# A change to a kernel

A Trainium2 kernel in raw Bass. Each change is traced through the code before it is run; then its result is given, and at the end why.

## The inputs

From the reference program:

~~~python
D_MODEL = 1024
BATCH = 1
SEQ = 512
DEPTH = 1
DEC_BATCH = 1
DEC_SEQ = 1024
PAST_LEN = 128
HEAD_DIM = 64
N_Q_A = 8
N_KV_A = 2
GROUP_A = N_Q_A // N_KV_A
N_HEADS_B = 8
WIDTH_A = N_Q_A * HEAD_DIM
WIDTH_B = N_HEADS_B * HEAD_DIM
MIX_WIDTH = WIDTH_A + WIDTH_B
KV_WIDTH_A = N_KV_A * HEAD_DIM
IN_PROJ_WIDTH = WIDTH_A + 2 * KV_WIDTH_A + 3 * WIDTH_B
Q_BLOCK = 128
GRID_W = 64
ROPE_AXIS_DIM = HEAD_DIM // 2
ROPE_THETA = 10000.0
NA_KH = 8
NA_KW = 16
D_FF = 2816
CONV_W = 3
PLE_DIM = 256
EPS = 1e-6
kernel_name = "hymba_gqa_natten_convffn_ple_encoder"
_drawn_inputs = setup_inputs
def setup_inputs(seed: int = 0) -> dict:
    key = jax.random.key(seed)
    ks = jax.random.split(key, 24)
    f32 = jnp.float32
    def nrm(k, shape, scale):
        return jax.random.normal(k, shape, f32) * scale
    def gain(k, shape):
        return 1.0 + 0.05 * jax.random.normal(k, shape, f32)
    return {
        "x_prompt": nrm(ks[0], (BATCH, SEQ, D_MODEL), 1.0),
        "x_sample": nrm(ks[1], (DEC_BATCH, DEC_SEQ, D_MODEL), 1.0),
        "p_prompt": nrm(ks[2], (DEPTH, BATCH, SEQ, PLE_DIM), 1.0),
        "p_sample": nrm(ks[3], (DEPTH, DEC_BATCH, DEC_SEQ, PLE_DIM), 1.0),
        "attn_norm": gain(ks[4], (DEPTH, D_MODEL)),
        "w_in": nrm(ks[5], (DEPTH, D_MODEL, IN_PROJ_WIDTH), D_MODEL ** -0.5),
        "q_norm_a": gain(ks[6], (DEPTH, HEAD_DIM)),
        "k_norm_a": gain(ks[7], (DEPTH, HEAD_DIM)),
        "rpb_b": nrm(ks[8], (DEPTH, N_HEADS_B, 2 * NA_KH - 1, 2 * NA_KW - 1), 0.1),
        "out_norm_a": gain(ks[9], (DEPTH, WIDTH_A)),
        "out_norm_b": gain(ks[10], (DEPTH, WIDTH_B)),
        "w_out": nrm(ks[11], (DEPTH, MIX_WIDTH, D_MODEL), MIX_WIDTH ** -0.5),
        "ffn_norm": gain(ks[12], (DEPTH, D_MODEL)),
        "w_up": nrm(ks[13], (DEPTH, D_MODEL, 2 * D_FF), D_MODEL ** -0.5),
        "conv_w": nrm(ks[14], (DEPTH, CONV_W, 2 * D_FF), CONV_W ** -0.5),
        "conv_b": nrm(ks[15], (DEPTH, 2 * D_FF), 0.02),
        "w_down": nrm(ks[16], (DEPTH, D_FF, D_MODEL), D_FF ** -0.5),
        "ple_norm": gain(ks[17], (DEPTH, D_MODEL)),
        "w_ple_gate": nrm(ks[18], (DEPTH, D_MODEL, D_MODEL), D_MODEL ** -0.5),
        "w_ple": nrm(ks[19], (DEPTH, PLE_DIM, D_MODEL), PLE_DIM ** -0.5),
        "final_norm": gain(ks[20], (D_MODEL,)),
    }
def setup_inputs(seed=0):
    import zlib
    import numpy as np
    out = dict(_drawn_inputs(seed))
    spreads = {}
    factors = {'conv_b': 4.965, 'ple_norm': 21.724}
    for name, (base, spread) in spreads.items():
        noise = np.random.default_rng([zlib.crc32(name.encode()), seed]).standard_normal(out[name].shape)
        drawn = base * np.exp(spread * noise) if base else spread * noise
        out[name] = __import__('jax').numpy.asarray(drawn.astype(out[name].dtype))
    for name, factor in factors.items():
        out[name] = (out[name] * factor).astype(out[name].dtype)
    return out
~~~

## The kernel

This version passes the check below. Parts that the changes do not touch are left out, as marked.

~~~python
from contextlib import ExitStack
import numpy as np
import concourse.bass as bass
from concourse import mybir
F32 = mybir.dt.float32
F32R = mybir.dt.float32r
ALU = mybir.AluOpType
ACT = mybir.ActivationFunctionType
AXX = mybir.AxisListType.X
P = 128
D = 1024
KT = D // P
TP, TS = 512, 1024
T = TP + TS
GT = 512
G = T // GT
DH = 64
NPAIR_A, NPAIR_B = 4, 4
NPAIR = NPAIR_A + NPAIR_B
# ... lines 20 to 23 left out
GRID = 64
NA_KH, NA_KW = 8, 16
RPB_R, RPB_C = 2 * NA_KH - 1, 2 * NA_KW - 1
NEG = 2.0 ** 100
QSCALE = 1.0 / np.sqrt(DH)
N_IN = 18
# ... lines 30 to 36 left out
NA_TILES = 5
ITEMS = 24
def item(m):
    s, n = divmod(m, 12)
    g, t = divmod(n, 4)
    return s, g, t, 3 * s + g
NA_ROWS, NA_COLS, VROWS = 8, 16, 4
NA_WIDE = P // VROWS
NA_LEFT = [min(max(NA_COLS * t - NA_KW // 2, 0), GRID - NA_WIDE) for t in range(GRID // NA_COLS)]
BLOCK_KEYS = VROWS * GRID
VBLOCKS = T // BLOCK_KEYS
KEY_BLOCKS = [(0, 2), (2, 3), (3, 3)]
TAB_BLOCK0 = [1, 1, 0]
TAB_ROWS, TAB_COLS = 4 * VROWS, NA_WIDE + NA_COLS
RPB_PADDED = (NA_ROWS + TAB_ROWS - 1, NA_COLS + TAB_COLS - 1)
def table_col(t):
    return NA_LEFT[t] - NA_COLS * t + NA_COLS
def window(kind, m):
    _, g, t, _ = item(m)
    if kind == "A":
        return (0, TP) if g == 0 else (TP, TS)
    block, n = KEY_BLOCKS[g]
# ... lines 59 to 67 stand in the diff
        def sem(name):
            return ctx.enter_context(nc.semaphore(name))
        base = ((nc.sbuf_base + 31) // 32) * 32
        KB = 1024
        class Region:
            def __init__(self, at):
                self.at = at
            def __call__(self, name, shape, dt=F32):
                h = nc.alloc_sbuf_tensor_at(name, [P] + list(shape), dt, offset=self.at)
                self.at += ((int(np.prod(shape)) * 4 + 31) // 32) * 32
# ... lines 78 to 88 left out
        rsum = c("rsum", [ITEMS])
        nmax = c("nmax", [ITEMS])
        rinv = c("rinv", [2, 4])
        ident = c("ident", [P])
        squares0 = c.at
# ... lines 94 to 96 left out
        gate_t = nc.alloc_sbuf_tensor_at("gate_t", [P, GT], F32, offset=squares0)
        assert c.at <= squares0 + 2 * KB, (c.at, squares0)
        B0 = squares0 + 2 * KB
# ... lines 100 to 105 left out
        H0 = c.at
        H = c("H", [KT, T])
        X0 = c.at
        END = nc.sbuf_usable_end
        def over(name, t, shape, dt=F32R, plus=0):
            return nc.alloc_sbuf_tensor_at(name, [P] + list(shape), dt, offset=t + plus)
        c = Region(H0)
        rstd = c("rstd", [T])
        slots = [c.at, c.at + 6 * KB]
# ... lines 115 to 117 left out
        late = c.at
# ... lines 119 to 121 left out
        oq, oql, oqh = over("oq", late, [T], F32), over("oql", late, [T]), over("oqh", late, [T], F32R, 6 * KB)
        qsq = over("qsq", late, [2, GT], F32, 12 * KB)
        mask_in, mask_r = over("mask_in", late, [T], F32, 16 * KB), over("mask_r", late, [T], F32R, 16 * KB)
        assert c.at == X0
# ... lines 126 to 131 left out
        obh = c("obh", [T], F32R)
        qs = c("qs", [G, GT])
        accx = c("accx", [2, GT])
        assert c.at <= END
        c = Region(late)
        QA0, KHA0, KLA0 = (c(name, [T]) for name in ("QA0", "KHA0", "KLA0"))
        c = Region(B0)
# ... lines 139 to 151 stand in the diff
        TR = c("TR", [TAB_ROWS, TAB_COLS])
        assert c.at <= H0 - 24 * KB, (c.at, H0)
        c = Region(X0)
        vraw = c("vraw", [T])
        acc_o = [c("acc_a", [T]), c("acc_b", [T])]
        sqo = c("sqo", [GT])
# ... lines 158 to 164 stand in the diff
        c = Region(X0 + 18 * KB)
        to = c("to", [2, 2, GT])
        sqh = c("sqh", [2, GT])
        assert c.at <= END
        c = Region(X0 + 6 * KB)
        u = c("u", [T])
# ... lines 171 to 174 left out
        assert c.at <= END, (c.at, END)
        c = Region(X0 + 6 * KB)
        acc_h = c("acc_h", [T])
        acc_g = nc.alloc_sbuf_tensor_at("acc_g", [P, 2, GT], F32, offset=X0 + 6 * KB)
        sqe = [gate_t, nc.alloc_sbuf_tensor_at("sqe", [P, GT], F32, offset=X0 + 10 * KB)]
        PH0 = nc.alloc_sbuf_tensor_at("PH0", [P, T], F32R, offset=X0 + 12 * KB)
        PL0 = nc.alloc_sbuf_tensor_at("PL0", [P, T], F32R, offset=X0 + 18 * KB)
        PH1 = nc.alloc_sbuf_tensor_at("PH1", [P, T], F32R, offset=X0 + 24 * KB)
        PL1 = nc.alloc_sbuf_tensor_at("PL1", [P, T], F32R, offset=X0 + 30 * KB)
        PH, PL = [PH0, PH1], [PL0, PL1]
        ps = ctx.enter_context(nc.psum_tensor("ps", [P, 8, GT], F32))
        def flat(t):
            return t.rearrange("p a b -> p (a b)")
# ... lines 188 to 190 left out
        def cols(g, n=GT):
            return slice(g * n, (g + 1) * n)
        c_ld = sem("c_ld")
        w_ld = [sem("w_ld0"), sem("w_ld1")]
        w_sc = sem("w_sc")
        w_hi = sem("w_hi")
        w_lo = sem("w_lo")
        w_done = sem("w_done")
        stage_end = [sem("stage_end")]
        stored = sem("stored")
# ... lines 201 to 203 left out
        def load_weight(sp, n, slot, wait=True):
            if wait:
                at_least(sp, w_lo, n - 1)
            src = a["w"][bass.ds(n, 1)].rearrange("a p n -> p (a n)")
            nc.sync.dma_start(raw[:, slot, :], src).then_inc(w_ld[slot], 16)
# ... lines 209 to 228 left out
        def three_pass(out, wh, wl, xh, xl, first, last):
            nc.tensor.matmul(out, wh, xh, start=first, stop=False)
            nc.tensor.matmul(out, wh, xl, start=False, stop=False)
            return nc.tensor.matmul(out, wl, xh, start=False, stop=last)
        def project(out, slot, g, ks=range(KT), first=True, last=True):
            for k in ks:
                mm = three_pass(out, WH[:, slot, cols(k, P)], WL[:, slot, cols(k, P)],
                                NH[:, k, cols(g)], NL[:, k, cols(g)], first and k == ks[0], last and k == ks[-1])
            return mm
        st_mm, st_std, st_r, st_bc, st_ok = (sem(f"st_{x}") for x in ("mm", "std", "r", "bc", "ok"))
# ... lines 239 to 251 left out
        def rms_spread(pe, call, b, number, bank, free=None):
# ... lines 253 to 255 left out
            for j in range(4):
                col = tok_r[:, 4 * b + j:4 * b + j + 1].to_broadcast([P, P])
                mm = nc.tensor.transpose(ps[:, bank, cols(j, P)], col, ident[:, :])
            mm.then_inc(st_bc, 1)
        def rms_row(act, number, bank, dst):
            act.wait_ge(st_bc, number)
            nc.scalar.activation(dst, ps[:, bank, :], ACT.Copy).then_inc(st_ok, 1)
        x_ld = [sem(f"x_ld{k}") for k in range(KT)]
        x_sq, x_acc, x_hi, x_lo = (sem(f"x_{x}") for x in ("sq", "acc", "hi", "lo"))
        p_rdy = sem("p_rdy")
        a_ev, b_ev = sem("a_ev"), sem("b_ev")
        q_sq, q_mean, q_std, q_rec, q_n, q_rot, q_part, q_fin = (
            sem(f"q_{x}") for x in ("sq", "mean", "std", "rec", "n", "rot", "part", "fin"))
        st_a, st_b, st_h = sem("st_a"), sem("st_b"), sem("st_h")
        a_hi, b_hi, h_hi, a_lo, b_lo, h_lo = (sem(x) for x in ("a_hi", "b_hi", "h_hi", "a_lo", "b_lo", "h_lo"))
        t_ldc = sem("t_ldc")
        BODIES = N_IN // 2
        PART = {(i, slot): "vqk"[(row - NA_TILES) % 3]
                for i in range(BODIES) for slot, row in ((0, 2 * i), (1, NA_TILES + i if i < NA_TILES else 2 * i + 1))
                if slot or i >= NA_TILES}
        ROW = {(i, slot): (2 * i + slot if i >= NA_TILES else NA_TILES + i) for i, slot in PART}
        HALF_EV, HALF_HI, HALF_LO, HALF_ST = (a_ev, b_ev), (a_hi, b_hi), (a_lo, b_lo), (st_a, st_b)
        def splits_before(i, slot):
            return sum(PART[x] != "v" for x in PART if x[1] == slot and x[0] < i)
        def stores_before(i, slot):
            return sum(16 if PART[x] == "v" else 32 for x in PART if x[1] == slot and x[0] < i)
        g_ld, begun, k_hi, k_lo, mk_ld, mk_hi, mk_st = (sem(x) for x in ("g_ld", "begun", "k_hi", "k_lo", "mk_ld", "mk_hi", "mk_st"))
        SMALL = [("eps", eps), ("ones_d", ones_d), ("ident", ident)]
# ... lines 284 to 294 left out
        def plain_view(t):
            return t[:] if len(t.shape) == 2 else flat(t[:])
# ... lines 297 to 302 left out
        def s1_sync(sp):
# ... lines 304 to 316 left out
            def store_plain(i, slot):
                row = ROW[i, slot]
                if PART[i, slot] == "v":
                    sp.wait_ge(HALF_EV[slot], 3 * (i + 1))
                    nc.sync.dma_start(a["qkv"][row], (ob if slot else oa)[:]).then_inc(HALF_ST[slot], 16)
                else:
                    sp.wait_ge(HALF_LO[slot], 3 * splits_before(i + 1, slot))
                    nc.sync.dma_start(a["qkh"][row], (obh if slot else oah)[:].bitcast(F32)).then_inc(HALF_ST[slot], 16)
                    nc.sync.dma_start(a["qkl"][row], (obl if slot else oal)[:].bitcast(F32)).then_inc(HALF_ST[slot], 16)
# ... lines 326 to 330 left out
            for i in range(1, BODIES):
# ... lines 332 to 346 left out
                if i == NA_TILES + 1:
                    sp.wait_ge(mk_st, 16)
                    sp.wait_ge(st_h, 32 * NA_TILES)
                    sp.wait_ge(q_mean, 3 * NA_TILES)
                    sp.wait_ge(q_fin, 3 * NA_TILES)
                    sp.wait_ge(x_lo, KT * G)
# ... lines 353 to 360 stand in the diff
            pool.sem_inc(w_sc, 2)
            for g in range(G):
                for k in range(1, KT):
                    pool.wait_ge(x_sq, KT * g + k + 1)
                    if k == 1:
                        if g > 1:
# ... lines 367 to 453 left out
        def s1_scalar(act):
            nc.scalar.dma_start(flat(gains[:]), a["gains"]).then_inc(g_ld, 16)
# ... lines 456 to 488 left out
            def row(g):
# ... lines 490 to 544 left out
        def s1_vector(dve):
# ... lines 546 to 561 left out
            def head_norm(i, g):
# ... lines 563 to 566 left out
                nc.vector.scalar_tensor_tensor(qn[:, g % 2, :], qs[:, g, :], qk_g[:, bass.ds(i, 1)], qstd[:, g % 2, :],
# ... lines 568 to 593 left out
            def out_plain(i, g, slot):
# ... lines 595 to 598 left out
                dst = (ob if slot else oa)[:, cols(g)]
                r = rstd[:, cols(g)]
                if PART[i, slot] == "q":
                    dst = dst.rearrange("p (t r c) -> p r t c", r=NA_ROWS, c=NA_COLS)
                    bank, r = (x.rearrange("p (r t c) -> p r t c", r=NA_ROWS, c=NA_COLS) for x in (bank, r))
                elif ROW[i, slot] > NA_TILES:
                    dst = dst.rearrange("p (b c r) -> p b r c", c=GRID, r=VROWS)
                    bank, r = (x.rearrange("p (b r c) -> p b r c", r=VROWS, c=GRID) for x in (bank, r))
                nc.vector.tensor_tensor(dst, bank, r, ALU.mult).then_inc(HALF_EV[slot], 1)
            def body(i):
                head = i <= NA_TILES
                first = out_plain if i >= NA_TILES else (lambda i, g, _: out_a(i, g))
# ... lines 611 to 613 left out
                first(i, 0, 0)
                if head:
                    head_norm(i - 1, 1)
                first(i, 1, 0)
# ... lines 618 to 620 left out
                first(i, 2, 0)
# ... lines 622 to 650 left out
            dve.wait_ge(st_ok, 2)
            out_a(0, 1)
            out_plain(0, 1, 1)
            dve.wait_ge(st_ok, 3)
            dve.wait_ge(t_ldc, 16 * len(LATER))
            out_a(0, 2)
            out_plain(0, 2, 1)
# ... lines 658 to 666 stand in the diff
            sem(x) for x in ("ri_ok", "r_rdy", "pv_done", "o_copy", "o_sum", "o_done", "o_sq", "o_acc", "v_rdy", "v_free"))
        O_FREE = T_FREE = ACC_FREE_O = V_FREE = 1
        TBANK, PVBANK, RBANK, VBANK = 4, 6, 7, 3
        PVBANK_B = (6, 2)
        QROW = {"A": lambda i: (i, 4, 5), "B": lambda i: (i * 3 + 6, i * 3 + 7, i * 3 + 8)}
        def probs(m, w):
            return PR[:, m % 2, 0:w]
        def score_bank(m, w):
            return flat(ps[:, 2 * (m % 2):2 * (m % 2) + 2, :])[:, 0:w]
# ... lines 676 to 679 left out
            h = len(b) // 2
            return [b[:h] + b[2 * h:], b[h:2 * h]]
        def places(w):
            b0, b1 = split_blocks(w)
            return sorted((kb, kn, n) for n, (kb, kn) in enumerate(b0 + b1))
        def fills(kind, p, name):
# ... lines 686 to 699 stand in the diff
        def piece(name, row, s):
            return a[name][bass.ds(row, 1), cols(s, DH), :].rearrange("a p n -> p (a n)")
        def load_queries(kind, i, s):
            row = QROW[kind](i)[0]
            load_pieces((piece("qkh", row, s), piece("qkl", row, s)), QS[kind][s], q_ld[kind][s])
            if kind == "B":
                nc.sync.dma_start(Q2[s][0:DH, :], piece("qkh", row, s)).then_inc(q_ld["B"][s], 16)
        def load_keys(kind, i, s):
            row = QROW[kind](i)[1]
            load_pieces((piece("qkh", row, s),) * 2, KH[kind][s], k_ld[kind][s])
            load_pieces((piece("qkl", row, s),) * (2 if kind == "A" else 1), KL[kind][s], k_ld[kind][s])
# ... lines 711 to 719 stand in the diff
            return t[:, (m // 2) % 2, n0 * b:n0 * b + n, cols(m % 2, P)]
        def turned_src(b, n):
            return ps[:, TBANK + b, 0:n * P].rearrange("p (a c) -> p a c", c=P)
        def turned_dst_b(m, w):
# ... lines 724 to 731 stand in the diff
            if m % 4 == 1 and m >= 5 and not middle:
# ... lines 733 to 747 stand in the diff
                    step(kind, p, i, m, before, after)
            steps("A", 0, 0, range(LAP), None, "A")
            for kind, p0, n, then in (("A", 0, NPAIR_A, "B"), ("B", NPAIR_A, NPAIR_B, None)):
                with eng.Fori(0, n - 1) as i:
                    steps(kind, i + p0, i, range(LAP, ITEMS), kind, kind)
                    steps(kind, i + (p0 + 1), i + 1, range(LAP), kind, kind)
                steps(kind, p0 + n - 1, n - 1, range(LAP, ITEMS), kind, then)
                if then:
                    steps(then, p0 + n, 0, range(LAP), kind, then)
            step("B", NPAIR, None, 0, "B", None)
            step("B", NPAIR, None, 1, "B", None)
        def s2_sync(sp):
# ... lines 760 to 765 stand in the diff
                                  ap=[[1, NA_COLS], [row, TAB_ROWS], [1, TAB_COLS]])
                    nc.sync.dma_start(TR[cols(r, NA_COLS), :, :], src).then_inc(t_ld[s], 16)
            def scored(p, s):
                sp.wait_ge(s_rdy, p * ITEMS + 12 * (s + 1))
            load_keys("A", 0, 1)
            load_queries("A", 0, 1)
            load_weight(sp, OUT0, 0)
            load_weight(sp, OUT0 + 1, 1)
# ... lines 774 to 782 stand in the diff
            load_masks(0)
            load_table(0, 0)
            with sp.Fori(1, NPAIR_A) as i:
                for s in range(2):
# ... lines 787 to 805 stand in the diff
            for n, (v, value) in enumerate(((neg1[:], -1.0), (acc_o[0][:], 0.0), (acc_o[1][:], 0.0))):
                at_least(pool, zeroed, n)
                nc.gpsimd.memset(v, value).then_inc(zeroed, 1)
            pool.wait_ge(zeroed, 3)
            scale_weight(pool, OUT0, 0, 1, OUT0 + 1)
            scale_weight(pool, OUT0 + 1, 1, 1, OUT0 + 2)
            def table(i, s):
                pool.wait_ge(t_ld[s], (i + 1) * (16 * NA_ROWS))
                if not isinstance(i, int) or i:
                    pool.wait_ge(m_done, i * ITEMS + ((NPAIR_A - 1) * ITEMS + 12 * (s + 1)))
                size = TAB_ROWS * TAB_COLS
                mirrored = bass.AP(tensor=TR, offset=size - 1, ap=[[size, P], [-VROWS * TAB_COLS, TAB_ROWS // VROWS], [-1, TAB_COLS], [-TAB_COLS, VROWS]])
                by_key = TE[s][:].rearrange("p a (b c) -> p a b c", c=VROWS)
                nc.gpsimd.tensor_tensor(by_key, mirrored, neg1[:].unsqueeze(1).unsqueeze(1).to_broadcast([P, TAB_ROWS // VROWS, TAB_COLS, VROWS]),
                                        ALU.mult).then_inc(tab[s], 1)
            def add(half, p, g):
                pool.wait_ge(o_sq, p * G + g + 1)
                pool.wait_ge(o_acc, p * G + g + ACC_FREE_O)
                v = acc_o[half][:, cols(g)]
                nc.gpsimd.tensor_tensor(v, v, sqo[:], ALU.add).then_inc(o_acc, 1)
            with pool.Fori(0, NPAIR_A - 1) as i:
                for g in range(G):
                    add(0, i, g)
            add(0, NPAIR_A - 1, 0)
            table(0, 0)
            add(0, NPAIR_A - 1, 1)
            add(0, NPAIR_A - 1, 2)
            table(0, 1)
            with pool.Fori(0, NPAIR_B - 1) as i:
                add(1, i + NPAIR_A, 0)
                table(i + 1, 0)
                add(1, i + NPAIR_A, 1)
                add(1, i + NPAIR_A, 2)
                table(i + 1, 1)
            for g in range(G):
# ... lines 841 to 847 stand in the diff
                    for j in range(6):
# ... lines 849 to 864 stand in the diff
                block, w = window("B", m)
                if m % 12 == 0:
                    pe.wait_ge(q_ld["B"][s], queries_landed("B", p))
                    pe.wait_ge(k_ld["B"][s], keys_landed("B", p))
                at = g * GT + t * P
                left = NA_LEFT[t] * VROWS
                out = by_block(ps[:, m % 2, 0:w])
                def keys(x):
                    return by_block(x[:].bitcast(F32R), BLOCK_KEYS)[:, block:block + w // P, left:left + P]
                nc.tensor.matmul(out, QS["B"][s][:, at:at + P].bitcast(F32R), keys(KH["B"][s]), start=True, stop=False)
                nc.tensor.matmul(out, Q2[s][:, at:at + P].bitcast(F32R), keys(KL["B"][s]), start=False, stop=True).then_inc(s_rdy, 1)
            def scores(kind, p, m):
                if kind == "B":
# ... lines 878 to 881 left out
                if m % 12 == 0:
                    pe.wait_ge(q_ld[kind][s], queries_landed(kind, p))
                    pe.wait_ge(k_ld[kind][s], keys_landed(kind, p))
# ... lines 885 to 891 left out
            def turn(kind, p, m):
                _, w = window(kind, m)
                pe.wait_ge(e_done, p * ITEMS + m + 1)
                if kind == "B":
                    pe.wait_ge(t_free[m % 2], fills("B", p, ("T", m)) - 1 + T_FREE)
                    for kb, kn in key_blocks(w):
                        mm = nc.tensor.transpose(ps[0:kn, TBANK + m % 2, cols(kb, P)], probs(m, w)[:, kb * P:kb * P + kn], ident[:, :])
                    mm.then_inc(t_rdy[m % 2], 1)
                    return
                for b, blocks in enumerate(split_blocks(w)):
                    pe.wait_ge(t_free[b], fills(kind, p, ("T", m)) - 1 + T_FREE)
                    for j, (kb, kn) in enumerate(blocks):
                        src = probs(m, w)[:, kb * P:kb * P + kn]
                        mm = nc.tensor.transpose(ps[0:kn, TBANK + b, cols(j, P)], src, ident[:, :])
                    mm.then_inc(t_rdy[b], 1)
            def norm_row(kind, p, b):
                pe.wait_ge(ri_ok, p * 6 + b + 1)
                pe.wait_ge(o_done, p * 6 + b + O_FREE)
                if kind == "B":
                    for t in range(4):
                        mm = nc.tensor.matmul(ps[cols(t % 2, DH), RBANK, cols(t // 2, P)], rinv[:, b % 2, t:t + 1].to_broadcast([P, DH]),
                                              ident[:, :], start=True, stop=True)
                    mm.then_inc(r_rdy, 1)
                    return
                for t in range(4):
                    mm = nc.tensor.transpose(ps[:, RBANK, cols(t, P)], rinv[:, b % 2, t:t + 1].to_broadcast([P, P]),
                                             ident[:, :])
                mm.then_inc(r_rdy, 1)
            def weigh(kind, p, b, m, queries):
                s = b // 3
                k0, w = window(kind, m)
                at = (m % 4) * P
                pe.wait_ge(t_free[0], fills(kind, p, ("T", m + queries // P - 1)) + T_FREE)
                pe.wait_ge(t_free[1], fills(kind, p, ("T", m + queries // P - 1)) + T_FREE)
# ... lines 926 to 928 left out
                for kb, kn, n in todo:
                    mm = nc.tensor.matmul(ps[cols(kb % 2, DH), PVBANK, at:at + queries], VA[s][0:kn, k0 // P + kb, :],
                                          PA[0:kn, (m // 2) % 2, n, c0:c0 + queries],
                                          start=kb < 2, stop=kb >= todo[-1][0] - 1)
                return mm
            def weigh_both(p, b, m, before):
# ... lines 935 to 949 stand in the diff
            def weigh_step(kind, p, m, before=None):
                if kind == "A" and m % 2 == 1:
                    mm = weigh(kind, p, (m - 3) // 4, m - 3, 2 * P)
                    if m % 4 == 1:
                        mm.then_inc(pv_done, 1)
                if kind == "B" and m % 2 == 0:
                    mm = weigh_both(p, (m - 2) // 4, m - 2, before)
                    if m % 4 == 0:
                        mm.then_inc(pv_done, 1)
            def step(kind, p, i, m, before, after):
                if i is not None:
                    if m + 2 < ITEMS:
                        pe.wait_ge(e_done if kind == "A" else m_done, p * ITEMS + m + 1)
                        scores(kind, p, m + 2)
                    elif after:
                        pe.wait_ge(e_done if kind == "A" else m_done, p * ITEMS + m + 1)
                        scores(after, p + 1, m + 2 - ITEMS)
                    turn(kind, p, m)
                if m >= 3 or kind == "B" and m == 2:
                    weigh_step(kind, p, m, before)
                elif m < 2 and before:
                    weigh_step(before, p - 1, m + ITEMS)
                if i is not None and m % 4 == 3:
                    norm_row(kind, p, m // 4)
                if i is not None:
                    new_values(kind, p, m, after, values_b)
            scores("A", 0, 0)
            values("A", 0, 0)
            scores("A", 0, 1)
            values("A", 0, 1)
            every_pair(pe, step)
        def s2_scalar(act):
# ... lines 982 to 990 stand in the diff
                act.wait_ge(m_done, p * ITEMS + m + 1)
                src = score_bank(m, w) if kind == "A" else SC[:, m % 2, 0:w]
                nc.scalar.activation(probs(m, w), src, ACT.Exp, bias=nmax[:, m:m + 1], scale=-1.0,
                                     accum_out=rsum[:, m:m + 1]).then_inc(e_done, 1)
            def turned(kind, p, m, b):
                _, w = window(kind, m)
                act.wait_ge(t_rdy[b], fills(kind, p, ("T", m)))
                if kind == "B":
                    nc.scalar.activation(turned_dst_b(m, w), turned_src(b, len(key_blocks(w))), ACT.Copy).then_inc(t_free[b], 1)
                else:
                    src = turned_src(b, len(split_blocks(w)[b]))
                    nc.scalar.activation(turned_dst(PA, m, w, b), src, ACT.Copy).then_inc(t_free[b], 1)
# ... lines 1003 to 1005 left out
            def out_copy(p, b):
                s, g = divmod(b, 3)
                act.wait_ge(pv_done, p * 6 + b + 1)
                act.wait_ge(o_done, p * 6 + b + O_FREE)
                nc.scalar.activation(osum[cols(s, DH), :], ps[DH:P, PVBANK, :], ACT.Copy).then_inc(o_copy, 1)
            def step(kind, p, i, m, before, after):
# ... lines 1012 to 1015 left out
                if kind == "A":
                    turned(kind, p, m, 0)
                    act.wait_ge(t_rdy[1], fills(kind, p, ("T", m)))
                elif m % 2 == 0:
                    turned(kind, p, m, 0)
                else:
                    act.wait_ge(t_rdy[1], fills(kind, p, ("T", m)))
                if m + 2 < ITEMS:
                    exps(kind, p, m + 2)
                elif after:
# ... lines 1026 to 1032 stand in the diff
                    out_copy(*over)
                if m == 3 and before is None:
                    act.wait_ge(all_stored, 1)
                if m == 3 and before:
                    square(p - 1, 2)
                if m == 19:
                    square(p, 0)
                if m == 23:
                    square(p, 1)
            def square(p, g):
                act.wait_ge(o_done, p * 6 + (3 + g + 1 + O_FREE))
                act.wait_ge(o_acc, p * G + g + ACC_FREE_O)
                src = H[:, bass.ds(p, 1), cols(g)].rearrange("p a n -> p (a n)")
                nc.scalar.activation(sqo[:], src, ACT.Square).then_inc(o_sq, 1)
            exps("A", 0, 0)
            values(0, 0)
            exps("A", 0, 1)
            values(0, 1)
            every_pair(act, step)
        def s2_vector(dve):
# ... lines 1053 to 1061 stand in the diff
                if kind == "A":
                    dve.wait_ge(s_rdy, p * ITEMS + m + 1)
                    nc.vector.tensor_reduce(nmax[:, m:m + 1], score_bank(m, w), AXX, ALU.min).then_inc(m_done, 1)
                else:
                    dve.wait_ge(e_done, p * ITEMS + m - 1)
                    dve.wait_ge(s_rdy, p * ITEMS + m + 1)
                    if m % 12 == 0:
                        dve.wait_ge(tab[s], p - NPAIR_A + 1)
                    dve.sem_inc(dve_passed, 1)
                    at = table_col(t) * VROWS
                    bias = TE[s][:, TAB_BLOCK0[g]:TAB_BLOCK0[g] + w // P, at:at + P]
# ... lines 1073 to 1075 left out
            def turned(kind, p, m):
                _, w = window(kind, m)
                dve.wait_ge(t_rdy[1], fills(kind, p, ("T", m)))
                if kind == "B":
# ... lines 1080 to 1082 left out
            def inverse(p, b):
                dve.wait_ge(e_done, p * ITEMS + 4 * b + 4)
                nc.vector.reciprocal(rinv[:, b % 2, :], rsum[:, 4 * b:4 * b + 4]).then_inc(ri_ok, 1)
            def out(kind, p, b):
                s, g = divmod(b, 3)
                rows = cols(s, DH)
                if kind == "B":
                    dve.wait_ge(pv_done, p * 6 + b + 1)
                    dve.wait_ge(o_copy, p * 6 + b + 1)
                    dst = H[rows, bass.ds(p, 1), cols(g)].rearrange("p a n -> p (a n)")
                    dst = dst.rearrange("p (r t c) -> p t r c", r=NA_ROWS, c=NA_COLS)
                    for half, done in enumerate((o_sum, o_done)):
                        v, r = (x.rearrange("p (t r c) -> p t r c", t=2, c=NA_COLS)
                                for x in (ps[cols(half, DH), PVBANK_B[b % 2], 0:2 * P], rspread[cols(half, DH), :]))
                        nc.vector.tensor_tensor(dst[:, half::2], v, r, ALU.mult).then_inc(done, 1)
                    return
                dve.wait_ge(o_copy, p * 6 + b + 1)
                nc.vector.tensor_tensor(osum[rows, :], ps[0:DH, PVBANK, :], osum[rows, :], ALU.add).then_inc(o_sum, 1)
                dve.wait_ge(o_sum, p * 6 + b + 1)
                dve.wait_ge(r_rdy, p * 6 + b + 1)
                dst = H[rows, bass.ds(p, 1), cols(g)].rearrange("p a n -> p (a n)")
                nc.vector.tensor_tensor(dst, osum[rows, :], ps[rows, RBANK, :], ALU.mult).then_inc(o_done, 1)
            def step(kind, p, i, m, before, after):
                own = kind if m > 1 else before
                over = read_out(kind, p, m, before, False)
                if i is not None:
                    if after is None and m in (20, 21):
                        split_lo(dve, OUT0 + m - 20, m - 20)
                    if m + 2 < ITEMS:
                        row_max(kind, p, m + 2)
                    elif after:
                        row_max(after, p + 1, m + 2 - ITEMS)
                    if kind == "A" or m % 2 == 1:
                        turned(kind, p, m)
                if over and own == "B":
                    out("B", *over)
# ... lines 1119 to 1131 stand in the diff
            values(0, 1)
            every_pair(dve, step)
        oh_hi, oh_lo, r_free, r_t, r_s, h_up, h_sq, h_acc, acc_zero = (
            sem(x) for x in ("oh_hi", "oh_lo", "r_free", "r_t", "r_s", "h_up", "h_sq", "h_acc", "acc_zero"))
        o_rdy = sem("o_rdy")
        n_hi, n_lo, u_done, c_ok, tap, gl_ok, mul_ok, m_hi, m_lo, d_rdy, h_add = (
            sem(x) for x in ("n_hi", "n_lo", "u_done", "c_ok", "tap", "gl_ok", "mul_ok", "m_hi", "m_lo", "d_rdy", "h_add"))
        e_cen, e_tap, e_gl, e_mul, e_hi, e_lo, e_rdy, e_add, f_sq, f_acc, f_hi, f_lo = (
            sem(x) for x in ("e_cen", "e_tap", "e_gl", "e_mul", "e_hi", "e_lo", "e_rdy", "e_add", "f_sq", "f_acc", "f_hi", "f_lo"))
        p_ld, p_hi, p_lo = sem("p_ld"), sem("p_hi"), sem("p_lo")
        acc_zero3, pl_rdy, gt_rdy, g_t, g_sig, g_mul, g_up, g_sq, g_acc, y_dve, y_pool, y_act, warmed = (
            sem(x) for x in ("acc_zero3", "pl_rdy", "gt_rdy", "g_t", "g_sig", "g_mul", "g_up", "g_sq", "g_acc", "y_dve", "y_pool", "y_act", "warmed"))
# ... lines 1144 to 1165 left out
        def s3_pool(pool):
            pool.sem_inc(h_acc, 1)
            pool.wait_ge(pv_done, NPAIR * 6)
# ... lines 1169 to 1193 left out
        def s3_tensor(pe):
# ... lines 1195 to 1212 left out
            def body(i, first=False):
                for second in range(2):
                    n = i * 2 + (OUT0 + second)
                    if first and second == 0:
# ... lines 1217 to 1228 left out
        def s3_scalar(act):
            act.wait_ge(pv_done, NPAIR * 6)
# ... lines 1231 to 1241 left out
            def squares(i, second):
                for g in range(G):
# ... lines 1244 to 1246 left out
                    src = H[:, bass.ds(i * 2 + second, 1), cols(g)].rearrange("p a n -> p (a n)")
                    nc.scalar.activation(sqh[:, (3 * second + g) % 2, :], src, ACT.Square).then_inc(h_sq, 1)
# ... lines 1249 to 1271 left out
        def s3_vector(dve):
# ... lines 1273 to 1278 left out
            def merge(i, second, g):
# ... lines 1280 to 1282 left out
                for half in range(2):
                    nc.vector.tensor_tensor(to[:, g % 2, half, :], ps[:, 2 * g + half, :],
                                            acc_o[half][:, cols(g)], ALU.mult).then_inc(r_free, 1)
# ... lines 1286 to 1345 left out
        def s4_pool(pool):
            pool.sem_inc(h_add, H_FREE)
            pool.sem_inc(mul_ok, 1)
# ... lines 1349 to 1454 left out
        def s4_scalar(act):
# ... lines 1456 to 1459 left out
            def centre(j, gate):
# ... lines 1461 to 1466 left out
                nc.scalar.activation((cg if gate else ca)[:], u[:], ACT.Identity, bias=convb[:, bass.ds(f, 1)],
                                     scale=convw[:, bass.ds(f, 1), 1:2].rearrange("p a b -> p (a b)")).then_inc(c_ok, 1)
# ... lines 1469 to 1516 left out
        def s4_vector(dve):
            for g in range(G):
                group_recip(dve, CALL4, g)
            def taps(j, gate, n):
                dve.wait_ge(w_done, n + 1)
                at_least(dve, tap, j * 8 + 4 * gate)
                nc.vector.tensor_tensor(u[:], flat(ps[:, 3 * gate:3 * gate + 3, :]), rstd_h[:], ALU.mult).then_inc(u_done, 1)
# ... lines 1524 to 1572 left out
            for x, chunk in enumerate(CHUNKS):
                nc.vector.tensor_tensor(u[:, chunk], flat(ps[:, 3:6, :])[:, chunk], rstd_h[:, chunk], ALU.mult).then_inc(u_done, 1)
# ... lines 1575 to 1626 left out
        def gate_ready(eng, q, x):
# ... lines 1628 to 1630 left out
            else:
                eng.wait_ge(gt_rdy, 4 * q + sum(y[1] < G - 1 for y in UNITS[q][:x + 1]))
# ... lines 1633 to 1635 left out
        def s5_sync(sp):
            for n in range(PLE0 + 2, NW):
                load_weight(sp, n, n % 2)
            for g in range(G):
                for m in range(KT):
                    if m < Y_DVE[g]:
                        sp.wait_ge(y_dve, sum(Y_DVE[:g]) + m + 1)
                    else:
                        sp.wait_ge(y_pool, KT * g - sum(Y_DVE[:g]) + m - Y_DVE[g] + 1)
                    nc.sync.dma_start(a["yT"][cols(m, P), cols(g)], H[:, m, cols(g)]).then_inc(stored, 16)
            sp.wait_ge(stored, 16 * KT * G)
        def s5_pool(pool):
# ... lines 1648 to 1652 left out
            for g in range(1, G):
                pool.wait_ge(st_ok, ROW6 + g + 1)
                pool.wait_ge(y_act, KT * (g + 1) - sum(Y_DVE[:g + 1]))
# ... lines 1656 to 1658 left out
        def s5_tensor(pe):
# ... lines 1660 to 1694 left out
            for q in range(NQ):
                if q:
                    pe.wait_ge(w_lo, PLE0 + 3 * q + 1)
                    for c in range(6):
                        pe.wait_ge(g_mul, 6 * (q - 1) + UNITS[q - 1].index(divmod(c, G)) + 1)
# ... lines 1700 to 1825 left out
        block = ctx.enter_context(nc.Block())
# ... lines 1827 to 1866 left out
def shape_constants():
# ... lines 1868 to 1873 left out
    first = k[k % 32 < 16]
# ... lines 1875 to 1935 left out
def program(nc, arrays):
# ... lines 1937 to 1942 left out
    a["qkv"] = nc.dram_tensor("qkv", (N_IN, P, T), F32, kind="Internal").ap()
# ... lines 1944 to 1958 left out
~~~

## The check

Each version is built for the chip and then run in the instruction-level simulator with its race detector on. The run must end, and the outputs must be finite and agree with the reference within bounds. A version can fail by a data race, a semaphore race, a deadlock, NaN or inf, wrong values, a read of memory that it has not written, or a refusal by the build. The simulator fills memory that was never written with NaN and refuses most reads of bytes that still belong to an earlier tile.

## Change 1, to the kernel above

~~~diff
--- before.py
+++ after.py
@@ -59,9 +59,7 @@
     return block, n * P
 def key_blocks(width):
     return [(k, min(P, width - P * k)) for k in range(-(-width // P))]
-V1_AT = 7
-V0_AT = ITEMS - 1
-VFILLS = 3
+V_FIRST = ITEMS - 1
 def build(nc, a):
     ctx = ExitStack()
     with ctx:
@@ -139,13 +137,13 @@
         QB0, Q1, KHB0, KH1, KLB0, KL1 = (c(name, [T]) for name in ("QB0", "Q1", "KHB0", "KH1", "KLB0", "KL1"))
         QS, KH, KL = ({"A": [x, y], "B": [z, y]} for x, y, z in ((QA0, Q1, QB0), (KHA0, KH1, KHB0), (KLA0, KL1, KLB0)))
         value_home = c.at
-        VA = [nc.alloc_sbuf_tensor_at(f"VA{s}", [P, T // P, DH], F32, offset=value_home + 6 * KB * s) for s in range(2)]
+        VA = [nc.alloc_sbuf_tensor_at(f"VA{s}", [P, T // P, DH], F32, offset=value_home + 3 * KB * s) for s in range(2)]
         c = Region(value_home + 12 * KB)
         probs_home = c.at
         PA = c("PA", [2, TS // P, 2 * P])
-        VF = [nc.alloc_sbuf_tensor_at(f"VF{s}", [P, len(NA_LEFT) * VBLOCKS, DH], F32, offset=value_home + 6 * KB * s) for s in range(2)]
         PF = nc.alloc_sbuf_tensor_at("PF", [P, 2, 3, 2 * P], F32, offset=probs_home)
         lows_home = c.at
+        VF = c("VF", [VBLOCKS, len(NA_LEFT), P])
         c = Region(lows_home + 16 * KB)
         PR = c("PR", [2, TS])
         SC = c("SC", [2, 3 * P])
@@ -158,7 +156,7 @@
         osum = c("osum", [GT])
         TE = [c(f"TE{s}", [TAB_ROWS // VROWS, TAB_COLS * VROWS]) for s in range(2)]
         rspread = c("rspread", [2 * P])
-        Q2 = [c("Q2_0", [T]), nc.alloc_sbuf_tensor_at("Q2_1", [P, T], F32, offset=lows_home)]
+        Q2 = [c("Q2_0", [T]), nc.alloc_sbuf_tensor_at("Q2_1", [P, T], F32, offset=value_home + 6 * KB)]
         assert c.at <= END, (c.at, END)
         c = Region(X0)
         rstd_h = c("rstd_h", [T])
@@ -353,8 +351,7 @@
                     sp.wait_ge(x_acc, (KT - 1) * G)
                     load_queries("A", 0, 0)
                     load_keys("A", 0, 0)
-                    for s in range(2):
-                        load_values("A", 0, s)
+                    load_values("A", 0)
             sp.wait_ge(t_ldc, 16 * len(LATER))
         def s1_pool(pool):
             nc.gpsimd.memset(warm[:], 0.0).then_inc(begun, 1)
@@ -658,9 +655,10 @@
             for i in range(1, BODIES):
                 body(i)
         t_ld, tab = ([sem(f"{x}{s}") for s in range(2)] for x in ("t_ld", "tab"))
-        q_ld, k_ld, v_ld = ({kind: [sem(f"{x}{kind}{s}") for s in range(2)] for kind in "AB"} for x in ("q_ld", "k_ld", "v_ld"))
+        q_ld, k_ld = ({kind: [sem(f"{x}{kind}{s}") for s in range(2)] for kind in "AB"} for x in ("q_ld", "k_ld"))
+        v_ld = {kind: sem(f"v_ld{kind}") for kind in "AB"}
         all_stored = sem("all_stored")
-        zeroed, pe_passed, dve_passed = sem("zeroed"), sem("pe_passed"), sem("dve_passed")
+        zeroed, pe_passed, dve_passed, sp_passed = (sem(x) for x in ("zeroed", "pe_passed", "dve_passed", "sp_passed"))
         s_rdy, m_done, e_done = sem("s_rdy"), sem("m_done"), sem("e_done")
         t_rdy, t_free = ([sem(f"{x}{b}") for b in range(2)] for x in ("t_rdy", "t_free"))
         ri_ok, r_rdy, pv_done, o_copy, o_sum, o_done, o_sq, o_acc, v_rdy, v_free = (
@@ -686,14 +684,12 @@
             if kind == "A":
                 return name[1] + 1 if name[0] == "V" else p * ITEMS + (name[1] + 3)
             return (p - NPAIR_A) * (ITEMS // 2) + (NPAIR_A * ITEMS + 2 + name[1] // 2 + 1)
-        def value_fills(p, s, k):
-            return (p - NPAIR_A) * (2 * VFILLS) + (VFILLS * s + k)
+        def value_fills(p, block):
+            return (p - NPAIR_A) * VBLOCKS + block
         def keys_landed(kind, p):
             return 64 if kind == "A" else (p - NPAIR_A) * 48 + 64
         def queries_landed(kind, p):
             return p * 32 + 32 if kind == "A" else (p - NPAIR_A) * 48 + 64
-        def values_landed(kind, p):
-            return 16 if kind == "A" else (p - NPAIR_A) * 16 + 16
         def load_pieces(src, dst, done):
             for half, x in enumerate(src):
                 nc.sync.dma_start(dst[cols(half, DH), :], x).then_inc(done, 16)
@@ -711,9 +707,9 @@
         def load_masks(s):
             nc.sync.dma_start(Q2[s][DH:P, :], a["na_mask"][0:DH]).then_inc(q_ld["B"][s], 16)
             nc.sync.dma_start(KL["B"][s][DH:P, :], a["na_mask"][DH:P]).then_inc(k_ld["B"][s], 16)
-        def load_values(kind, i, s):
+        def load_values(kind, i):
             row = QROW[kind](i)[2]
-            nc.sync.dma_start(vraw[cols(s, DH), :], piece("qkv", row, s)).then_inc(v_ld[kind][s], 16)
+            nc.sync.dma_start(vraw[:], a["qkv"][bass.ds(row, 1)].rearrange("a p n -> p (a n)")).then_inc(v_ld[kind], 16)
         def turned_dst(t, m, w, b):
             n0 = len(split_blocks(w)[0])
             n = len(split_blocks(w)[b])
@@ -724,8 +720,8 @@
             return PF[:, (m // 2) % 2, 0:len(key_blocks(w)), cols(m % 2, P)]
         def value_src(b):
             return ps[:, TBANK + b, 0:6 * DH].rearrange("p (a c) -> p a c", c=DH)
-        def value_part(s, k):
-            return VF[s][:, 8 * k:8 * k + 8, :], ps[:, VBANK, :].rearrange("p (a c) -> p a c", c=DH)
+        def value_part(block):
+            return flat(VF[:, block, :, :]), ps[:, VBANK, :]
         def read_out(kind, p, m, before, middle):
             if m == 1 and before and not middle:
                 return p - 1, 5
@@ -733,15 +729,12 @@
                 return p, (m - 5) // 4
             return None
         LAP = 4
-        def new_values(kind, p, m, after, values_b, mine=range(VFILLS)):
-            k = m - V1_AT
-            if kind == "B" and k in mine:
-                values_b(p, 1, k)
-            k = m + 1
-            if kind == "B" and 0 < k and k in mine:
-                values_b(p, 0, k)
-            if m == V0_AT and after == "B" and 0 in mine:
-                values_b(p + 1, 0, 0)
+        def new_values(kind, p, m, after, values_b, mine=range(VBLOCKS)):
+            block = m + 1
+            if kind == "B" and block in mine:
+                values_b(p, block)
+            if m == V_FIRST and after == "B" and 0 in mine:
+                values_b(p + 1, 0)
         def every_pair(eng, step):
             def steps(kind, p, i, ms, before, after):
                 for m in ms:
@@ -760,6 +753,7 @@
             def load_table(i, s):
                 if not isinstance(i, int) or i or s:
                     sp.wait_ge(tab[1 - s], i + s)
+                    sp.sem_inc(sp_passed, 1)
                 row = RPB_PADDED[1]
                 for r in range(NA_ROWS):
                     src = bass.AP(tensor=a["rpb_tensor"], offset=(i * 2 + s) * (RPB_PADDED[0] * row) + row * r,
@@ -774,9 +768,8 @@
             sp.wait_ge(st_a, stores_before(BODIES, 0))
             sp.wait_ge(st_b, stores_before(BODIES, 1))
             sp.sem_inc(all_stored, 1)
-            for s in range(2):
-                sp.wait_ge(t_rdy[1], fills("A", 0, ("V", s)))
-                load_values("B", 0, s)
+            sp.wait_ge(t_rdy[1], fills("A", 0, ("V", 1)))
+            load_values("B", 0)
             load_queries("B", 0, 0)
             load_keys("B", 0, 0)
             sp.wait_ge(mk_st, 16)
@@ -787,19 +780,20 @@
                     scored(i - 1, s)
                     load_queries("A", i, s)
             scored(NPAIR_A - 1, 1)
+            load_table(0, 1)
+            load_queries("B", 0, 1)
             load_keys("B", 0, 1)
-            sp.wait_ge(pv_done, NPAIR_A * 6)
-            load_queries("B", 0, 1)
             load_masks(1)
-            load_table(0, 1)
             with sp.Fori(1, NPAIR_B) as i:
+                sp.wait_ge(v_rdy, value_fills(i + (NPAIR_A - 1), VBLOCKS))
+                sp.sem_inc(sp_passed, 1)
+                load_values("B", i)
                 for s in range(2):
                     scored(i + (NPAIR_A - 1), s)
+                    sp.sem_inc(sp_passed, 1)
+                    load_table(i, s)
                     load_queries("B", i, s)
                     load_keys("B", i, s)
-                    sp.wait_ge(v_rdy, value_fills(i + (NPAIR_A - 1), s, VFILLS))
-                    load_values("B", i, s)
-                    load_table(i, s)
         def s2_pool(pool):
             for s, count in ((o_done, O_FREE), (o_acc, ACC_FREE_O), (t_free[0], T_FREE), (t_free[1], T_FREE), (v_free, V_FREE)):
                 pool.sem_inc(s, count)
@@ -841,7 +835,7 @@
                 add(1, NPAIR - 1, g)
         def s2_tensor(pe):
             def values(kind, p, s):
-                pe.wait_ge(v_ld[kind][s], values_landed(kind, p))
+                pe.wait_ge(v_ld["A"], 16)
                 for b in range(2):
                     pe.wait_ge(t_free[b], fills(kind, p, ("V", s)) - 1 + T_FREE)
                     pe.sem_inc(pe_passed, 1)
@@ -849,16 +843,14 @@
                         mm = nc.tensor.transpose(ps[:, TBANK + b, cols(j, DH)], vraw[cols(s, DH), cols(6 * b + j, P)],
                                                  ident[cols(s, DH), cols(s, DH)])
                     mm.then_inc(t_rdy[b], 1)
-            def values_b(p, s, k):
-                if k == 0:
-                    pe.wait_ge(v_ld["B"][s], values_landed("B", p))
-                pe.wait_ge(v_free, value_fills(p, s, k) + V_FREE)
+            def values_b(p, block):
+                if block == 0:
+                    pe.wait_ge(v_ld["B"], (p - NPAIR_A) * 16 + 16)
+                pe.wait_ge(v_free, value_fills(p, block) + V_FREE)
                 pe.sem_inc(pe_passed, 1)
-                for j in range(8):
-                    left, block = divmod(8 * k + j, VBLOCKS)
-                    at = block * BLOCK_KEYS + NA_LEFT[left] * VROWS
-                    keys = vraw[cols(s, DH), at:at + P]
-                    mm = nc.tensor.transpose(ps[:, VBANK, cols(j, DH)], keys, ident[cols(s, DH), cols(s, DH)])
+                for j, left in enumerate(NA_LEFT):
+                    at = block * BLOCK_KEYS + left * VROWS
+                    mm = nc.tensor.transpose(ps[:, VBANK, cols(j, P)], vraw[:, at:at + P], ident[:, :])
                 mm.then_inc(v_rdy, 1)
             def scores_b(p, m):
                 s, g, t, _ = item(m)
@@ -935,15 +927,14 @@
                 s = b // 3
                 for half in range(2):
                     pe.wait_ge(t_free[half], fills("B", p, ("T", m + half)) + T_FREE)
-                if m % 12 < 4:
-                    pe.wait_ge(v_free, value_fills(p, s, VFILLS - 1 + m % 12 // 2) + V_FREE)
+                if m < 12 and m % 4 == 0:
+                    pe.wait_ge(v_free, value_fills(p, sum(KEY_BLOCKS[m // 4])) + V_FREE)
                 if m % 4 == 0:
                     pe.wait_ge(o_done, p * 6 + b - 1 + (before == "A" and m == 0) + O_FREE)
                 first, w = window("B", m)
                 for kb, kn in key_blocks(w):
                     for half in range(2):
-                        block = VBLOCKS * ((m + half) % 4) + first + kb
-                        mm = nc.tensor.matmul(ps[cols(half, DH), PVBANK_B[b % 2], cols((m // 2) % 2, P)], VF[s][0:kn, block, :],
+                        mm = nc.tensor.matmul(ps[cols(half, DH), PVBANK_B[b % 2], cols((m // 2) % 2, P)], VF[0:kn, first + kb, (m + half) % 4, cols(s, DH)],
                                               PF[0:kn, (m // 2) % 2, kb, cols(half, P)],
                                               start=kb == 0, stop=kb == len(key_blocks(w)) - 1)
                 return mm
@@ -982,9 +973,9 @@
             def values(p, s):
                 act.wait_ge(t_rdy[0], fills("A", p, ("V", s)))
                 nc.scalar.activation(VA[s][:, 0:6, :], value_src(0), ACT.Copy).then_inc(t_free[0], 1)
-            def values_b(p, s, k):
-                act.wait_ge(v_rdy, value_fills(p, s, k) + 1)
-                dst, src = value_part(s, k)
+            def values_b(p, block):
+                act.wait_ge(v_rdy, value_fills(p, block) + 1)
+                dst, src = value_part(block)
                 nc.scalar.activation(dst, src, ACT.Copy).then_inc(v_free, 1)
             def exps(kind, p, m):
                 _, w = window(kind, m)
@@ -1026,7 +1017,7 @@
                     exps(after, p + 1, m + 2 - ITEMS)
                 if after is None and m in (19, 20):
                     split_hi(act, OUT0 + m - 19, m - 19, OUT0 + m - 18)
-                new_values(kind, p, m, after, values_b, (0, 2))
+                new_values(kind, p, m, after, values_b, (0, 2, 4))
                 if kind == "B" and m % 4 == 3:
                     spread_copy(p, m // 4)
                 if over and own == "A":
@@ -1053,9 +1044,9 @@
             def values(p, s):
                 dve.wait_ge(t_rdy[1], fills("A", p, ("V", s)))
                 nc.vector.tensor_copy(VA[s][:, 6:12, :], value_src(1)).then_inc(t_free[1], 1)
-            def values_b(p, s, k):
-                dve.wait_ge(v_rdy, value_fills(p, s, k) + 1)
-                nc.vector.tensor_copy(*value_part(s, k)).then_inc(v_free, 1)
+            def values_b(p, block):
+                dve.wait_ge(v_rdy, value_fills(p, block) + 1)
+                nc.vector.tensor_copy(*value_part(block)).then_inc(v_free, 1)
             def row_max(kind, p, m):
                 s, g, t, _ = item(m)
                 _, w = window(kind, m)
@@ -1119,13 +1110,13 @@
                 if i is not None:
                     if m % 4 == 2:
                         inverse(p, m // 4)
-                    new_values(kind, p, m, after, values_b, (1,))
                     if m == 3 and before is None:
                         dve.wait_ge(all_stored, 1)
                     if m % 4 == 2:
                         ready = read_out(kind, p, m - 1, before, False)
                         if ready and (kind if m > 2 else before) == "A":
                             out("A", *ready)
+                    new_values(kind, p, m, after, values_b, (1, 3, 5))
             row_max("A", 0, 0)
             values(0, 0)
             row_max("A", 0, 1)
~~~

### Trace

1. The diff, in order.
 - `V1_AT`, `V0_AT` and `VFILLS` give way to `V_FIRST = 23`.
 - VA shrinks to a 3 KB pitch. VF becomes one tensor `[6, 4, 128]` at `lows_home`. `Q2_1` moves to `value_home + 6 KB`.
 - `load_values` moves all 128 partitions of `vraw` at once, and `v_ld` becomes one semaphore per kind. `sp_passed` is added.
 - `value_fills`, `value_part`, `new_values`, and `values_b` on PE, ACT and DVE now count key blocks 0..5.
 - Sync order changes: `load_table(0, 1)` and `load_queries("B", 0, 1)` come earlier, the `pv_done` wait goes, and the loop is reordered.
 - The `v_free` waits and lhsT indices of `weigh_both` change. DVE calls `new_values` at the end of its step.

2. Space. VA is 12·64·4 = 3072 B, so the two fill value_home +0..6 KB. `Q2_1` is 1536·4 = 6 KB at +6..12. PA starts at +12 and takes 2·8·256·4 = 16 KB, so `lows_home` is +28 KB. VF is 6·4·128·4 = 12288 B, inside the 16 KB before PR. The layout lines between `QB0` and `SC` are all visible and nothing overlaps. Several other allocations are left out, so stage-1 and stage-3 aliases cannot be listed. The first VF write follows the attention of pair 3, and the visible stage 3 entries wait for `pv_done` of all pairs.

3. Does removing `pv_done >= 24` expose `Q2_1` or `Q1`? `scored(3, 1)` waits for `s_rdy >= 96`, when every A score has finished reading Q1, KH1 and KL1. `Q2_1` now lies on bytes that neither VA nor PA holds, so the A weighing does not read them. The mask rows go into `Q2[1][DH:P]` and `KL1[DH:P]` after the same wait. The count is 48 + 16 = 64, as `keys_landed` and `queries_landed` expect.

4. `vraw`. The A load brings row 5 to all partitions, and both PE calls wait for 16. The B load waits for `t_rdy[1] >= 2`. The value 2 comes from the last transpose of V1, and the Trainium skill's TensorE page says matmuls complete in program order, so the four groups are done. It also follows `all_stored`. In the loop, i = 1 waits for `v_rdy >= 6`, i = 2 for 12, i = 3 for 18: all six blocks of the preceding pair are turned. PE waits for `v_ld["B"] >= 16(p-4) + 16` at block 0: 16, 32, 48, 64. No second load can fill an earlier count.

5. Fill schedule. Block 0 of pair 4 is issued at A m=23. Blocks 1..5 are issued at m = 0..4. ACT takes 0, 2, 4 (m = 23, 1, 3); DVE takes 1, 3, 5 (m = 0, 2, 4). Each block has one copier. PE waits for `v_free >= block + 1`, starting at 1, so bank 3 is copied out before it is refilled, and the two engines' increments are serialized through PE. In phase A, bank 3 holds scores of odd items; item 23 is released by the `e_done` wait in `turn`, ahead of `values_b`. Later B scores use banks 0 and 1, and `PVBANK_B` uses 6 and 2. The last pair has `after` None, so there is no seventh fill.

6. Shapes and contents. Four transposes of `vraw[:, at:at + P]` (128×128, full `ident`) fill 4·128 = 512 columns, one bank. `flat(VF[:, block, :, :])` is also `[128, 512]` F32. The largest `at` is 5·256 + 32·4 = 1408, ending at 1536 exactly. The weighing reads `VF[0:kn, first + kb, (m + half) % 4, cols(s, DH)]`: first is 0, 2 or 3, the largest block is 3 + 2 = 5, `(m + half) % 4` is the item's t, and the last dimension picks the head's 64 channels. All are SBUF operands on partitions 0..127.

7. Are blocks copied before being read? The wait at weighing m=0 is fills(2) + 1, blocks 0 and 1; at m=4 fills(5) + 1, blocks 0..4; at m=8 fills(6) + 1, all. Those match windows (0,2), (2,3), (3,3). Items 12..23 reuse them in place and need no wait.

8. Are blocks overwritten too early, with VF single-buffered across pairs? Block 0 is refilled at m=23; its last reader is items 12..15, weighed by step 16. Block 1 likewise. Block 2 is refilled at m=1; items 16..19 are its last readers, weighed by step 20. Block 3 is refilled at m=2, while items 22 and 23 are weighed at step 0 of the next pair. Each copier waits for `v_rdy`, raised by a transpose after those matmuls on PE, and in-order completion protects the old data. This holds for 4 and 5.

9. Does the moved DVE call deadlock? At the first B pair, step 2, PE runs `weigh_both(4, 0, 0)`, which waits for `o_done >= 4·6 - 1 + 1 + 1 = 25`, produced by DVE's `out("A", 3, 5)`. Only afterwards does PE issue block 3. DVE now does `out("A")` first, then waits for block 3. The out needs `o_copy` 24, from ACT at step 1. ACT first copies block 2 there, which PE can issue once DVE has copied block 1 at step 0; PE's A weighing precedes it in step 1. The inverse at m=2 needs item 3's exponential, which ACT did at step 1. No cycle remains. The other trips: block 5 at DVE step 4 needs ACT's block 4 copy at step 3, whose earlier waits look only to DVE step 3 and PE step 3.

10. Does the earlier table load block sync? `load_table(0, 1)` waits for `tab[0] >= 1`, from pool after `add(0, 3, 0)`, fed by `square(3, 0)` at m=19. It needs no B data. The s=1 queries are wanted only at m=12 of pair 4. In the loop, `load_table(i, 0)` waits for `tab[1] >= i`, whose pool predecessor needs `square` at m=3 of pair i+3; next-pair queries are wanted at its step 22. `load_table(i, 1)` waits for `tab[0] >= i + 1`, reached after m=19 of that pair, long before m=12 of the next. TR is free each time because `tab` follows its read, and TE's rewrite still waits for `m_done`.

11. `sp_passed` is incremented only and nobody shown waits on it; the semaphore total falls by one net.

12. Weighing up: every suspicion closed. The riskiest new access is the refill of the single VF while the previous pair still weighs blocks 3..5; the line `act.wait_ge(v_rdy, value_fills(p, block) + 1)` and its DVE twin close it through PE order. The step-2 order on DVE is the closest approach to a hang and is resolved by placing `new_values` last. What remains is aliasing with left-out allocations. The forecast is that the version passes.

Verdict before the run: it passes the check (chance of passing: 86 in 100).

### Result

The version passed the check.

## Why change 1 passed

A near version deadlocked:

~~~text
DeadlockException: Deadlock detected!
simulate(): machine quiescent with 23 timeline(s) still parked — deadlock:
  Core 0: PE waits for DVE, DVE waits for PE.
  The program has branches, so an instruction said to be still to come may never run.
  Core 0: PE is stuck at I-3188 (Matmult, kernel.py:934): o_done (Sem184) is 24 and must be >= 25. DVE I-9206 (TensorTensor, kernel.py:1092) would add 1, but comes 3 instructions after I-9201, where DVE is stuck; 12 more instructions would add to it.
[cut]
~~~

From that version to this one:

~~~diff
--- before.py
+++ after.py
@@ -659,5 +659,5 @@
         v_ld = {kind: sem(f"v_ld{kind}") for kind in "AB"}
         all_stored = sem("all_stored")
-        zeroed, pe_passed, dve_passed = sem("zeroed"), sem("pe_passed"), sem("dve_passed")
+        zeroed, pe_passed, dve_passed, sp_passed = (sem(x) for x in ("zeroed", "pe_passed", "dve_passed", "sp_passed"))
         s_rdy, m_done, e_done = sem("s_rdy"), sem("m_done"), sem("e_done")
         t_rdy, t_free = ([sem(f"{x}{b}") for b in range(2)] for x in ("t_rdy", "t_free"))
@@ -754,4 +754,5 @@
                 if not isinstance(i, int) or i or s:
                     sp.wait_ge(tab[1 - s], i + s)
+                    sp.sem_inc(sp_passed, 1)
                 row = RPB_PADDED[1]
                 for r in range(NA_ROWS):
@@ -786,7 +787,9 @@
             with sp.Fori(1, NPAIR_B) as i:
                 sp.wait_ge(v_rdy, value_fills(i + (NPAIR_A - 1), VBLOCKS))
+                sp.sem_inc(sp_passed, 1)
                 load_values("B", i)
                 for s in range(2):
                     scored(i + (NPAIR_A - 1), s)
+                    sp.sem_inc(sp_passed, 1)
                     load_table(i, s)
                     load_queries("B", i, s)
@@ -1108,5 +1111,4 @@
                     if m % 4 == 2:
                         inverse(p, m // 4)
-                    new_values(kind, p, m, after, values_b, (1, 3, 5))
                     if m == 3 and before is None:
                         dve.wait_ge(all_stored, 1)
@@ -1115,4 +1117,5 @@
                         if ready and (kind if m > 2 else before) == "A":
                             out("A", *ready)
+                    new_values(kind, p, m, after, values_b, (1, 3, 5))
             row_max("A", 0, 0)
             values(0, 0)
~~~

The likeliest break was DVE order at `m == 2` of the first B pair. PE, in `weigh_both(4, 0, 0)`, waits for `o_done` to reach 4·6 - 1 + 1 + 1 = 25 before it issues block 3 later in the same step. The 25 comes from `out("A", 3, 5)`, the 24th output on top of the starting 1.

In the near version DVE called `new_values(kind, p, m, after, values_b, (1, 3, 5))` before that output, so it waited for `v_rdy` to reach 4, which only PE's block 3 raises. The message shows PE held with `o_done` at 24 and needing 25, and DVE I-9206 (the output) coming after I-9201, where DVE is stuck. I-9201 is likely the block 3 wait, since the message does not print its semaphore.

Here the call stands after `out("A", *ready)`, so the output is made first. Its `o_copy` of 24 comes from ACT at step 1, after block 2, which needs DVE's block 1 from step 0.

The rule comes from the code and the message: DVE passes its waits in program order. The single VF is safe because a refill waits for a `v_rdy` raised behind PE's last reads. The `sp_passed` increments differ too; the near run stopped in the deadlock, so their need is not run.

On a chip. No chip run of this version is shown, and a pass in the simulator leaves that open.

The trace in hindsight. The forecast was right. Step 9 decided it, with the same threshold of 25 for `o_done` that the message prints; its 24 is the count of `o_copy`, not the stuck value of `o_done`. Step 12 named the placing of `new_values` last. Step 8 closed the single-buffer risk.

False in step 2: "The first VF write follows the attention of pair 3". Block 0 is copied at `m == 23` of pair 3, while items 20 to 23 are weighed only at steps 23 and 1. This is harmless, because VF starts at `lows_home`, past PA's 16 KB. Also too broad in step 2 is "nothing overlaps": `PF` is allocated at `probs_home`, on PA's bytes, in both versions.

Step 3 rested partly on left-out lines for the A scores. Step 2 left aliases with unprinted allocations open, and the pass settles those for the checker only. Step 11 gave `sp_passed` no purpose, and no run isolates it.

To carry over. When a copy moves between queues or steps, list each engine's waits in program order for the first trip across a phase change. Check that no engine waits for a fill ahead of the output that the filling engine itself needs first.
